# A change to a kernel

A Trainium2 kernel in raw Bass. Each change is traced through the code before it is run; then its result is given, and at the end why.

## The inputs

From the reference program:

~~~python
D_MODEL = 1024
BATCH = 1
SEQ = 2048
DEPTH = 1
HEAD_DIM = 64
MIX_WIDTH = D_MODEL
A_WIDTH = MIX_WIDTH // 4
A_HEADS = A_WIDTH // HEAD_DIM
CHUNK = 128
B_WIDTH = MIX_WIDTH // 2
B_HEADS = B_WIDTH // HEAD_DIM
B_KV_HEADS = B_HEADS // 4
KV_WIDTH = B_KV_HEADS * HEAD_DIM
WINDOW = 128
BLOCK = WINDOW
N_BUCKETS = 32
MAX_DISTANCE = 128
C_WIDTH = MIX_WIDTH - A_WIDTH - B_WIDTH
CONV_WIDTH = 31
IN_WIDTH = 2 * A_WIDTH + B_WIDTH + 2 * KV_WIDTH + 2 * C_WIDTH
N_EXPERTS = 32
N_GROUPS = 4
EXPERTS_PER_GROUP = N_EXPERTS // N_GROUPS
TOP_K = 2
D_EXPERT = D_MODEL // 2
MOE_BLOCK = 128
ALPHA = (2 * DEPTH) ** 0.25
BETA = (8 * DEPTH) ** -0.25
LN_EPS = 1e-5
ADA_SCALE = 0.2
NEG_INF = -1e30
kernel_name = 'hybrid_gmlp_swa_conformer_grouped_moe_encoder'
_drawn_inputs = setup_inputs
def setup_inputs(seed: int = 0) -> dict:
    key = jax.random.key(seed)
    ks = iter(jax.random.split(key, 40))
    def nrm(shape, s=1.0):
        return s * jax.random.normal(next(ks), shape, jnp.float32)
    L = DEPTH
    return {
        'x': nrm((BATCH, SEQ, D_MODEL)),
        'c': nrm((BATCH, D_MODEL)),
        'ada_w': nrm((L, D_MODEL, 6 * D_MODEL), ADA_SCALE * D_MODEL ** -0.5),
        'ada_b': nrm((L, 6 * D_MODEL), 0.02),
        'w_in': nrm((L, D_MODEL, IN_WIDTH), D_MODEL ** -0.5),
        'b_in': nrm((L, IN_WIDTH), 0.02),
        'gmlp_ln_g': 1.0 + nrm((L, A_WIDTH), 0.02),
        'gmlp_ln_b': nrm((L, A_WIDTH), 0.02),
        'gmlp_ws': nrm((L, A_HEADS, CHUNK, CHUNK), CHUNK ** -0.5),
        'gmlp_bs': 1.0 + nrm((L, A_HEADS, CHUNK), 0.02),
        'attn_sink': nrm((L, B_HEADS), 0.5),
        'conv_w': nrm((L, CONV_WIDTH, C_WIDTH), CONV_WIDTH ** -0.5),
        'conv_b': nrm((L, C_WIDTH), 0.02),
        'conv_ln_g': 1.0 + nrm((L, C_WIDTH), 0.02),
        'conv_ln_b': nrm((L, C_WIDTH), 0.02),
        'w_out': nrm((L, MIX_WIDTH, D_MODEL), BETA * MIX_WIDTH ** -0.5),
        'b_out': nrm((L, D_MODEL), 0.02),
        'ln_mix_g': 1.0 + nrm((L, D_MODEL), 0.02),
        'ln_mix_b': nrm((L, D_MODEL), 0.02),
        'w_gate': nrm((L, N_EXPERTS, D_MODEL, D_EXPERT), D_MODEL ** -0.5),
        'w_up': nrm((L, N_EXPERTS, D_MODEL, D_EXPERT), D_MODEL ** -0.5),
        'w_down': nrm((L, N_EXPERTS, D_EXPERT, D_MODEL), BETA * D_EXPERT ** -0.5),
        'ln_ffn_g': 1.0 + nrm((L, D_MODEL), 0.02),
        'ln_ffn_b': nrm((L, D_MODEL), 0.02),
        'rel_bias': nrm((N_BUCKETS, B_HEADS), 0.5),
        'router_w': nrm((D_MODEL, N_EXPERTS), D_MODEL ** -0.5),
        'router_bias': nrm((N_EXPERTS,), 0.01),
    }
def setup_inputs(seed=0):
    import zlib
    import numpy as np
    out = dict(_drawn_inputs(seed))
    spreads = {}
    factors = {'gmlp_ln_g': 3.631,
     'gmlp_ln_b': 4.599,
     'gmlp_bs': 3.406,
     'attn_sink': 8.0,
     'conv_ln_g': 3.731,
     'conv_ln_b': 6.593,
     'ln_ffn_g': 2.827,
     'ln_ffn_b': 2.91}
    for name, (base, spread) in spreads.items():
        noise = np.random.default_rng([zlib.crc32(name.encode()), seed]).standard_normal(out[name].shape)
        drawn = base * np.exp(spread * noise) if base else spread * noise
        out[name] = __import__('jax').numpy.asarray(drawn.astype(out[name].dtype))
    for name, factor in factors.items():
        out[name] = (out[name] * factor).astype(out[name].dtype)
    return out
~~~

## The kernel

This version passes the check below. Parts that the changes do not touch are left out, as marked.

~~~python
import math
from contextlib import ExitStack
import numpy as np
import concourse.bass as bass
from concourse import mybir
ALU = mybir.AluOpType
ACT = mybir.ActivationFunctionType
AX = mybir.AxisListType
F32 = mybir.dt.float32
F32R = mybir.dt.float32r
I32 = mybir.dt.int32
P = 128
D = 1024
SEQ = 2048
TILES = SEQ // P
DC = D // P
HD = 64
A_W, A_HEADS = 256, 4
B_W, B_HEADS, KV_HEADS = 512, 8, 2
C_W, TAPS = 256, 31
HALO = TAPS // 2
CC = C_W // P
# ... lines 23 to 29 left out
N_BUCKETS, MAX_DISTANCE = 32, 128
# ... lines 31 to 36 left out
HALF = 512
ROWS = 32
# ... lines 39 to 50 left out
GU_SLOTS, DOWN_SLOTS = 3, 2
GU_BY_ACT, GU_BY_DVE = (1, 3, 5, 7), (0, 2, 4, 6)
# ... lines 53 to 59 stand in the diff
                  ("group_tie", GROUPS * GROUPS), ("e_plus_1", E), ("e_from_32", E), ("block_starts", SLOTS - 1),
                  ("minus_half", 1), ("masked", 1), ("list_column", 2), ("gu_slot_steps", E), ("eps", 1),
# ... lines 62 to 100 left out
    half, exact = N_BUCKETS // 2, N_BUCKETS // 4
# ... lines 102 to 114 left out
    def one(self):
        self.n += 1
        return 1
# ... lines 118 to 126 left out
    if any(not isinstance(value, int) for _, value in waits):
        engine.wait_ge(*met)
    for sem, value in waits:
# ... lines 130 to 132 left out
GATE, VALUE, SGU_V, SGU_U, KEY, VAL, QUERY = range(7)
CHUNK_KINDS = ((GATE, VALUE), (GATE, VALUE), (SGU_V, SGU_V), (SGU_U, SGU_U), (KEY, VAL), (QUERY, QUERY),
               (QUERY, QUERY))
CHUNK_PAIRS = len(CHUNK_KINDS)
CHUNKS = 2 * CHUNK_PAIRS
PER_HALF = 4 * CHUNK_PAIRS
UNITS = 2 * PER_HALF
MACROS = SEQ // HALF
QPAIRS = B_HEADS // 2
EDGE = 32
SPAN = SEQ // 2
CONV_FIRST = (0, SPAN - EDGE // 2)
CONV_COUNT = (SPAN - EDGE // 2, SPAN + EDGE // 2)
LN_WINDOWS = (((0, 512), (512, 496)), ((0, 352), (352, 344), (696, 344)))
# ... lines 147 to 153 stand in the diff
    h, r = divmod(n, PER_HALF)
    return h, r // 4, r % 4 // 2, r % 2
# ... lines 156 to 161 stand in the diff
EMPTIED_BY_DVE = (VALUE, KEY, QUERY)
QUERY_CHUNKS = slice(2 * 5, 2 * 7)
MINUS_SCALE = -HD ** -0.5
def project_tokens(nc, io, keep, block):
    with ExitStack() as ctx:
        def sb(name, shape, dt=F32):
            return ctx.enter_context(nc.sbuf_tensor(name, shape, dt))
        def sem(name):
            keep["done_semaphores"].append(nc.alloc_semaphore(name=name))
            return keep["done_semaphores"][-1]
        const = keep["const"]
        C = {k: const[:, a:b] for k, (a, b) in CONST.items()}
        ident = C["identity"]
        k_all, v_all, carry = keep["k_all"], keep["v_all"], keep["carry"]
        x_raw = keep["x_raw"]
        x_hi = [sb(f"x_hi_{m}", [P, DC, HALF], F32R) for m in range(2)]
        x_lo = [sb(f"x_lo_{m}", [P, DC, HALF], F32R) for m in range(2)]
        w_raw = [sb(f"w_raw_{i}", [P, DC, P]) for i in range(2)]
        w_hi = [sb(f"w_hi_{i}", [P, DC, P], F32R) for i in range(2)]
        w_lo = [sb(f"w_lo_{i}", [P, DC, P], F32R) for i in range(2)]
        v_nat = sb("v_nat", [P, 4, A_W])
        val_T = sb("val_T", [P, HALF])
        ada_b_rows = sb("ada_b_rows", [P, 2, HALF])
        mod_rows = ada_b_rows
        g_ws = sb("g_ws", [P, A_HEADS, P])
        g_bs = sb("g_bs_rows", [P, A_HEADS, P])
        g_shift = sb("g_shift", [P, A_W])
        g_bias = sb("g_bias", [P, 2, P])
        g_gain = sb("g_gain", [P, 2])
        v_stat = sb("v_stat", [P, 4, 6])
        v_mean = sb("v_mean", [P, 4, 2])
# ... lines 193 to 199 stand in the diff
        gelu_v, gelu_u = sb("gelu_v", [P, 2, HALF]), sb("gelu_u", [P, 2, HALF])
        sig = sb("sig", [P, 2, HALF])
        tmp = sb("sgu_tmp", [P, 2, HALF])
        conv = sb("conv", [P, CC, SPAN + EDGE // 2])
        cat_stage = sb("cat_stage", [P, 2, 2, HALF])
        std = sb("conv_std", [P, SPAN + EDGE // 2])
        cw = sb("cw", [P, CC, TAPS + 3])
# ... lines 207 to 213 stand in the diff
                    conv[:, :, :].rearrange("p a b -> p (a b)")[:, 0:2 * D]]
        wo_stage = [x[:, :, :].rearrange("p a b -> p (a b)") for x in (gelu_v, v_nat)]
        wo_stage_hi = gelu_u[:, :, :].rearrange("p a b -> p (a b)")
        gain1 = tmp[:, :, :].rearrange("p a b -> p (a b)")
        ada_late = [x_raw[:, 4 * i:4 * i + 4, :].rearrange("p a b -> p (a b)") for i in range(2)]
        banks = [ctx.enter_context(nc.psum_tensor(f"proj_bank{b}", [P, HALF], F32)) for b in range(8)]
# ... lines 220 to 227 stand in the diff
            sem("late_used"), sem("rows_read"), sem("rows_ready"), sem("rows_stored"))
        toe_filled, toe_ready, toe_stored, toe_spread = (
# ... lines 230 to 234 left out
        bias_filled, bias_ready = sem("bias_filled"), sem("bias_ready")
        x_landed = [sem(f"x_landed_{i}") for i in range(4)]
        x_mod_act, x_mod_dve, x_high, x_low = sem("x_mod_act"), sem("x_mod_dve"), sem("x_high"), sem("x_low")
        w_landed = [sem(f"w_landed_{i}") for i in range(2)]
        w_high, w_low = sem("w_high"), sem("w_low")
        filled, act_emptied, dve_emptied, kq_high = (
# ... lines 241 to 246 left out
        conv_steps, dve_steps = sem("conv_steps"), sem("dve_steps")
# ... lines 248 to 251 left out
        cat_stored = [sem(f"cat_stored_{i}") for i in range(2)]
# ... lines 253 to 258 stand in the diff
            h, m = divmod(macro, 2)
# ... lines 260 to 274 left out
        def _(sp):
            sp.dma_start(ada_c[:, :], io["c"]).then_inc(consts_landed, 16)
            sp.dma_start(const[:, :], io["const"]).then_inc(consts_landed, 16)
# ... lines 278 to 287 stand in the diff
                    sp.wait_ge(w_low, c - 1)
                sp.dma_start(w_raw[side][:, :, :].rearrange("p a b -> p (a b)"), io["w_in"][2 * p + side]
                             ).then_inc(w_landed[side], 16)
            def load_x(macro, piece):
                sp.dma_start(x_raw[:, 2 * piece:2 * piece + 2, :].rearrange("p a b -> p (a b)"),
                             io["xT"][macro, :, 2 * HALF * piece:2 * HALF * (piece + 1)]
# ... lines 294 to 300 stand in the diff
            def store_cat(index, dst):
                sp.wait_ge(cat_low, index + 1)
                for hl in range(2):
                    sp.dma_start(dst(hl), cat_stage[:, index % 2, hl, 0:dst(hl).shape[-1]] if len(dst(hl).shape) == 2
                                 else cat_stage[:, index % 2, hl, :].rearrange("p (t c) -> p t c", c=P)
                                 ).then_inc(cat_stored[index % 2], 16)
# ... lines 307 to 315 left out
            def store_q(n):
                h, p, m, side = unit_of(n)
                at = units_up_to(n, (QUERY,)) - 1
                sp.wait_ge(dve_emptied, units_up_to(n, EMPTIED_BY_DVE))
                for hl in range(2):
# ... lines 321 to 333 stand in the diff
                h, p, m, side = unit_of(n)
# ... lines 335 to 350 stand in the diff
                if h == 0 and r == 20:
# ... lines 352 to 358 stand in the diff
                if h == 0 and r == 27:
                    for piece in range(4):
                        sp.wait_ge(x_low, 2 * DC + 2 * (piece + 1))
# ... lines 362 to 365 left out
                if h == 1 and r == 6:
                    sp.dma_start(keep["sink"][:, :], io["sink"]).then_inc(keep["band_landed"], 16)
                    sp.wait_ge(toe_spread, 16)
                    sp.wait_ge(x_low, DC * MACROS)
# ... lines 370 to 373 left out
                    for t in range(2):
                        for slot in range(2):
                            sp.wait_ge(q_stored[slot], 16 * units_up_to(PER_HALF - 1, (QUERY,)))
                        sp.dma_start(keep["q_tile"][:, t].rearrange("p a b c -> p (a b c)").bitcast(F32),
                                     io["q"][t].rearrange("p a b c -> p (a b c)")).then_inc(keep["q_landed"][t], 16)
            store_q(UNITS - 1)
# ... lines 380 to 403 stand in the diff
                    else:
                        pe.wait_ge(dve_emptied, units_up_to(n - 3, EMPTIED_BY_DVE))
                pe.wait_ge(w_low, chunk_of(h, p, side) + 1)
                for k in range(DC):
                    if p == 0 and side == 0:
                        pe.wait_ge(x_low, DC * macro + k + 1)
                    mm(bank[:, :], w_hi[side][:, k, :], x_hi[m][:, k, :], start=(k == 0), stop=False)
                    mm(bank[:, :], w_hi[side][:, k, :], x_lo[m][:, k, :], start=False, stop=False)
                    last = mm(bank[:, :], w_lo[side][:, k, :], x_hi[m][:, k, :], start=False, stop=(k == DC - 1))
                last.then_inc(filled, 1)
# ... lines 414 to 421 stand in the diff
                    last = mm(banks[ADA_BANK][32 * q:32 * q + 32, :], ada_silu[:, k:k + 1].to_broadcast([P, 32]),
                              ada_late[i % 2][:, q * HALF:(q + 1) * HALF], start=(k == 0), stop=(k == DC - 1))
                last.then_inc(late_used, 1)
            def transpose_sgu(macro):
                pe.wait_ge(act_emptied, units_up_to(PER_HALF * (macro // 2) + 9 + 2 * (macro % 2), EMPTIED_BY_ACT))
# ... lines 427 to 433 left out
                for i in range(4):
                    for c in range(2):
                        at = (i % 2) * A_W + c * P
                        last = tr(banks[V_BANKS[i // 2]][:, at:at + P], gelu_v[:, c, i * P:(i + 1) * P], ident)
                last.then_inc(vT_filled, 1)
            def mix(macro):
                pe.wait_ge(v_norm_ready, macro + 1)
                if macro > 0:
# ... lines 442 to 448 stand in the diff
                            head = 2 * c + hh
                            last = mm(banks[MIX_BANKS[c]][HD * hh:HD * hh + HD, i * P:(i + 1) * P],
                                      v_nat[:, i, head * HD:(head + 1) * HD], g_ws[:, head, :], start=True, stop=True)
                last.then_inc(mix_filled, 1)
            def transpose_val(macro):
                pe.wait_ge(act_emptied, units_up_to(PER_HALF * (macro // 2) + 17 + 2 * (macro % 2), EMPTIED_BY_ACT))
# ... lines 455 to 475 left out
            def conv_var(h):
                for w in range(len(LN_WINDOWS[h])):
                    n = LN_WINDOWS[h][w][1]
                    pe.wait_ge(sq_ready, windows_before(h, w) + 1)
                    for c in range(CC):
# ... lines 481 to 489 stand in the diff
                    transpose_sgu(2 * h)
# ... lines 491 to 506 left out
        def _(dve):
            tt, ts, stt, copy = (nc.vector.tensor_tensor, nc.vector.tensor_scalar, nc.vector.scalar_tensor_tensor,
                                 nc.vector.tensor_copy)
            steps = Count()
            steps.begin(0)
            def after():
                dve.wait_ge(dve_steps, steps.now())
            def low(out, raw, high):
                return tt(out, raw, high, ALU.subtract)
# ... lines 516 to 540 stand in the diff
                if CHUNK_KINDS[p][side] == QUERY:
                    stt(w_lo[side][:, :, :], w_raw[side][:, :, :], MINUS_SCALE, w_hi[side][:, :, :].bitcast(F32),
# ... lines 543 to 568 stand in the diff
                        done = CC * TAPS * h + TAPS * c + tap
# ... lines 570 to 575 stand in the diff
                        else:
# ... lines 577 to 580 left out
            def normalise_sgu(macro):
                dve.wait_ge(vT_filled, macro + 1)
                for i in range(4):
                    bank = banks[V_BANKS[i // 2]]
                    last = nc.vector.bn_stats(v_stat[:, i, :], bank[:, (i % 2) * A_W:(i % 2 + 1) * A_W])
                last.then_inc(dve_steps, steps.one())
# ... lines 587 to 644 left out
            def split_yc(h):
                for w in range(len(LN_WINDOWS[h])):
                    n = LN_WINDOWS[h][w][1]
                    for c in range(CC):
                        index = yc_index(h, w, c)
                        dve.wait_ge(cat_high, index + 1)
                        low(cat_stage[:, index % 2, 1, 0:n].bitcast(F32R), conv[:, c, conv_cols(h, w)],
                            cat_stage[:, index % 2, 0, 0:n]).then_inc(cat_low, 1)
            for h in range(2):
                taps = convolve(h)
# ... lines 655 to 661 stand in the diff
                        if h == 1 and p == 0 and m == 0:
# ... lines 663 to 669 stand in the diff
                            ).then_inc(dve_emptied, 1)
                    elif kind == KEY:
# ... lines 672 to 681 left out
                    if WO_AT <= n < WO_AT + 2 * WO_ROWS:
                        k, low_part = divmod(n - WO_AT, 2)
                        if low_part:
                            dve.wait_ge(wo_high, k + 1)
                            stage = wo_stage[k % 2]
                            low(stage.bitcast(F32R), stage, wo_stage_hi).then_inc(wo_low, 1)
# ... lines 688 to 695 left out
                    if m == 1 and next_pair(h, p)[0] < 2:
                        split_w(*next_pair(h, p), side)
# ... lines 698 to 705 stand in the diff
                        dve.wait_ge(rows_read, part + 1)
                        rows = slice(0, P // 2) if part == 0 else slice(0, P)
# ... lines 708 to 730 left out
            keep["invert"], keep["split_late_yc"] = invert, split_late_yc
# ... lines 732 to 745 stand in the diff
            def split_w(h, p, side):
# ... lines 747 to 776 stand in the diff
                act.wait_ge(val_filled, macro + 1)
                nc.scalar.copy(v_all[:, 4 * macro:4 * macro + 4, :].rearrange("p a b -> p (a b)"),
                               banks[VAL_BANK][:, :]).then_inc(val_emptied, 1)
            def high_ya(macro):
                for c in range(2):
                    index = ya_index(macro, c)
                    act.wait_ge(ya_ready, 2 * macro + c + 1)
                    if index >= 2:
                        act.wait_ge(cat_stored[index % 2], 32 * (index // 2))
                    nc.scalar.copy(cat_stage[:, index % 2, 0, :].bitcast(F32R), gelu_u[:, c, :]).then_inc(cat_high, 1)
# ... lines 787 to 790 left out
            def root(h):
                for w in range(len(LN_WINDOWS[h])):
                    act.wait_ge(var_filled, windows_before(h, w) + 1)
                    af(std[:, conv_cols(h, w)], banks[LN_BANKS[h][w]][:, 0:LN_WINDOWS[h][w][1]], ACT.Sqrt,
                       bias=C["eps"]).then_inc(std_ready, 1)
# ... lines 796 to 810 left out
            def late_silu(w):
                cols, n, at = conv_cols(1, w), LN_WINDOWS[1][w][1], windows_before(1, w)
                act.wait_ge(norm_ready, at + 1)
                for c in range(CC):
                    last = af(conv[:, c, cols], conv[:, c, cols], ACT.Silu, bias=cw[:, c, TAPS + 2:TAPS + 3],
                              scale=cw[:, c, TAPS + 1:TAPS + 2])
# ... lines 817 to 820 left out
                else:
                    act.wait_ge(vT_filled, MACROS)
                    act.wait_ge(cat_low, N_STAGED)
                    act.wait_ge(dve_emptied, units_up_to(PER_HALF + 7, EMPTIED_BY_DVE))
                act.wait_ge(silu_ready, at + 1)
                for c in range(CC):
                    nc.scalar.copy(late_cat[CC * w + c][:, 0, 0:n].bitcast(F32R), conv[:, c, cols]
                                   ).then_inc(late_cat_high, 1)
# ... lines 829 to 840 stand in the diff
                        act.wait_ge(vT_filled, macro)
# ... lines 842 to 869 stand in the diff
                    split_w(*next_pair(h, p), side)
                if WO_AT <= n < WO_AT + 2 * WO_ROWS and (n - WO_AT) % 2 == 0:
                    k = (n - WO_AT) // 2
                    act.wait_ge(wo_scaled, k + 1)
                    if k > 0:
# ... lines 875 to 882 stand in the diff
                    for k in range(DC):
                        split_x(2, k)
                if h == 0 and r == 27:
                    for k in range(DC):
                        modulate(3, k)
                        act.wait_ge(x_mod_act, BEFORE_X2 + DC + k + 1)
# ... lines 889 to 945 left out
        def sb(name, shape, dt=F32):
            return ctx.enter_context(nc.sbuf_tensor(name, shape, dt))
        def sem(name):
            return ctx.enter_context(nc.semaphore(name))
        const = keep["const"]
        C = {k: const[:, a:b] for k, (a, b) in CONST.items()}
        ident = C["identity"]
# ... lines 953 to 1001 left out
        S = [ctx.enter_context(nc.psum_tensor(f"psum_scores{g}", [P, HALF], F32)) for g in range(2)]
# ... lines 1003 to 1013 left out
        x_landed = [sem(f"x_tile_landed_{i}") for i in range(2)]
# ... lines 1015 to 1290 left out
            def low(out, raw, high):
                return tt(out, raw, high, ALU.subtract)
# ... lines 1293 to 1351 left out
            def modulate(t):
                dve.wait_ge(xn_ready, t + 1)
                if t > 0:
                    dve.wait_ge(h2_stored, 16 * t)
                    dve.wait_ge(h2T_filled, 2 * t)
                tt(h2[:, :], xn[:, :], h2_gain[:, :], ALU.mult).then_inc(h2_steps, 1)
                dve.wait_ge(h2_steps, t + 1)
                tt(h2[:, :], h2[:, :], h2_shift[:, :], ALU.add).then_inc(h2_ready, 1)
# ... lines 1360 to 1403 left out
                def after():
                    dve.wait_ge(router_steps, n.now())
# ... lines 1406 to 1512 left out
                def after():
                    dve.wait_ge(table_steps, made.now())
# ... lines 1515 to 1764 left out
        def sb(name, shape, dt=F32):
            return ctx.enter_context(nc.sbuf_tensor(name, shape, dt))
# ... lines 1767 to 1776 left out
        def sb(name, shape, dt=F32):
            return ctx.enter_context(nc.sbuf_tensor(name, shape, dt))
        def sem(name):
            return ctx.enter_context(nc.semaphore(name))
        const = keep["const"]
        C = {k: const[:, a:b] for k, (a, b) in CONST.items()}
        ident = C["identity"]
# ... lines 1784 to 1788 left out
        xT = sb("xT", [P, DC, ROWS])
# ... lines 1790 to 1830 left out
        def blocks(engine, but=0):
# ... lines 1832 to 2169 left out
def build(nc, io):
    with ExitStack() as ctx:
# ... lines 2172 to 2188 left out
        with ExitStack() as mixing:
            keep["k_all"] = mixing.enter_context(nc.sbuf_tensor("k_all", [P, 2, SEQ], F32R))
            keep["v_all"] = mixing.enter_context(nc.sbuf_tensor("v_all", [P, TILES, KV_W], F32))
            keep["x_raw"] = mixing.enter_context(nc.sbuf_tensor("x_raw", [P, DC, HALF], F32))
            keep["q_tile"] = mixing.enter_context(nc.sbuf_tensor("q_tile", [P, 2, QPAIRS, 2, P], F32R))
            keep["band_landed"] = mixing.enter_context(nc.semaphore("band_landed"))
            keep["q_landed"] = [mixing.enter_context(nc.semaphore(f"q_landed_{i}")) for i in range(2)]
# ... lines 2196 to 2199 left out
def kernel(**inputs):
# ... lines 2201 to 2227 left out
    arrays = {
        "const": const,
        "onehot": onehot,
# ... lines 2231 to 2238 stand in the diff
        "b_in": columns(a["b_in"][0][in_order]),
        "g_gain": columns(a["gmlp_ln_g"][0]),
# ... lines 2241 to 2260 left out
    io = {k: nc.dram_tensor(f"in_{k}", v.shape, mybir.dt.from_np(v.dtype), kind="ExternalInput").ap()
          for k, v in arrays.items()}
# ... lines 2263 to 2265 left out
    io["h2"] = nc.dram_tensor("h2_kept", (TILES + PAD_TILES, P, D), F32, kind="Internal").ap()
# ... lines 2267 to 2282 left out
~~~

## The check

Each version is built for the chip and then run in the instruction-level simulator with its race detector on. The run must end, and the outputs must be finite and agree with the reference within bounds. A version can fail by a data race, a semaphore race, a deadlock, NaN or inf, wrong values, a read of memory that it has not written, or a refusal by the build. The simulator fills memory that was never written with NaN and refuses most reads of bytes that still belong to an earlier tile.

## Change 1, to the kernel above

~~~diff
--- before.py
+++ after.py
@@ -53,7 +53,8 @@
 DOWN_BY_ACT, DOWN_BY_DVE = (1, 3), (0, 2)
 ADA_COLS = 6 * D // P
 ADA_PARTS, ADA_RING = 3, 4
-N_PARAMS = 7
+N_PARAMS = 6
+N_CONSTS = 6
 CONST = {}
 _at = 0
 for _name, _n in (("identity", P), ("ones", P), ("mean_c", P), ("earlier", P), ("expert_tie", E * EPG),
@@ -147,7 +148,9 @@
 LN_BANKS = ((7, 4), (7, 3, 6))
 TAPS_AT = {4: 3, 5: 3, 6: 3, 7: 3, 8: 4, 9: 4, 10: 2, 11: 3, 12: 1, 13: 2, 14: 3, 15: 2, 16: 4, 17: 4, 18: 3, 19: 4,
            20: 3, 21: 4, 22: 4, 23: 3}
-ADA_AT = 2
+ADA_AT = 4
+FIRST = (0, 2, 1, 3)
+ADA_AHEAD = 2
 WO_AT = 17
 WO_ROWS = DC + 1
 def unit_of(n):
@@ -156,6 +159,10 @@
 def kind_of(n):
     _, p, _, side = unit_of(n)
     return CHUNK_KINDS[p][side]
+def filled_by(n):
+    return FIRST.index(n) + 1 if n < len(FIRST) else n + 1
+def bank_of(n):
+    return 3 if n == 3 else n % 3
 def units_up_to(n, kinds):
     return sum(kind_of(i) in kinds for i in range(n + 1))
 EMPTIED_BY_ACT = (GATE, SGU_V, SGU_U, VAL)
@@ -193,7 +200,7 @@
         v_var, v_rstd = sb("v_var", [P, 4]), sb("v_rstd", [P, 4])
         ada_c, ada_sig, ada_silu = sb("ada_c", [P, DC]), sb("ada_sig", [P, DC]), sb("ada_silu", [P, DC])
         ada_b = sb("ada_b_sb", [P, 2 * DC])
-        mod, mod1 = sb("mod", [P, 2 * DC]), sb("mod1", [P, 2 * DC])
+        mod = sb("mod", [P, 2 * DC])
         relb = sb("relb", [N_BUCKETS + 1, B_HEADS])
         q_stage = sb("q_stage", [P, 2, 2, HALF])
         y_win = sb("y_win", [P, CC, EDGE + SPAN + EDGE // 2])
@@ -207,7 +214,8 @@
         b_in = sb("b_in_cols", [P, CHUNKS])
         onehot = v_nat[0:N_BUCKETS + 1, 0:2, :].rearrange("p a b -> p (a b)")
         toe = v_nat[0:B_HEADS, 2:4, :].rearrange("p a b -> p (a b)")
-        ada_sum = [gelu_v[:, :, :].rearrange("p a b -> p (a b)"), gelu_u[:, :, :].rearrange("p a b -> p (a b)")]
+        ada_rows = gelu_v[:, 0, 0:2 * P]
+        x_next = [tmp[:, 0, :], tmp[:, 1, :], gelu_u[:, 0, :], gelu_u[:, 1, :]]
         ada_ring = [q_stage[:, :, :, :].rearrange("p a b c -> p (a b c)"),
                     cat_stage[:, :, :, :].rearrange("p a b c -> p (a b c)"),
                     y_win[:, :, :].rearrange("p a b -> p (a b)")[:, 0:2 * D],
@@ -220,8 +228,8 @@
         V_BANKS, MIX_BANKS, VAL_BANK, ADA_BANK = (3, 4), (5, 6), 3, 7
         consts_landed, params_landed = sem("consts_landed"), sem("params_landed")
         ada_landed = [sem(f"ada_landed_{i}") for i in range(ADA_RING)]
-        ada_used, ada_summed, mod_ready, mod1_ready = (
-            sem("ada_used"), sem("ada_summed"), sem("mod_ready"), sem("mod1_ready"))
+        ada_used, ada_copied, ada_summed, mod_ready = (
+            sem("ada_used"), sem("ada_copied"), sem("ada_summed"), sem("mod_ready"))
         ada_sig_ready, ada_silu_ready = sem("ada_sig_ready"), sem("ada_silu_ready")
         late_landed = [sem(f"ada_late_landed_{i}") for i in range(2)]
         late_used, rows_read, rows_ready, rows_stored = (
@@ -253,6 +261,10 @@
         q_bias_ready = sem("q_bias_ready")
         late_cat = [cat_stage[:, 0], cat_stage[:, 1], gelu_v, gelu_u, tmp, sig]
         late_cat_high, late_cat_low, yc_stored = sem("late_cat_high"), sem("late_cat_low"), sem("yc_stored")
+        def x_at(macro, k):
+            return 2 * k + macro + 1 if macro < 2 else DC * macro + k + 1
+        def raw_x(macro, k):
+            return x_next[k % 4] if macro == 1 else x_raw[:, k, :]
         def windows_before(h, w):
             return sum(len(LN_WINDOWS[i]) for i in range(h)) + w
         def ya_index(macro, c):
@@ -278,10 +290,16 @@
             sp.dma_start(ada_b[:, :], io["ada_b"]).then_inc(consts_landed, 16)
             sp.dma_start(relb[:, :], io["relb"]).then_inc(consts_landed, 16)
             sp.dma_start(onehot, io["onehot"]).then_inc(consts_landed, 16)
-            for k in range(DC):
+            def load_ada(k):
                 if k >= ADA_RING:
                     sp.wait_ge(ada_used, k - ADA_RING + 1)
                 sp.dma_start(ada_ring[k % ADA_RING], io["ada_w"][k]).then_inc(ada_landed[k % ADA_RING], 16)
+            def load_pair(k):
+                if k >= 4:
+                    sp.wait_ge(x_low, x_at(1, k - 4))
+                for macro in range(2):
+                    sp.dma_start(raw_x(macro, k), io["xT"][macro, :, HALF * k:HALF * (k + 1)]
+                                 ).then_inc(x_landed[k % 4], 16)
             def load_w(h, p, side):
                 c = chunk_of(h, p, side)
                 if c >= 2:
@@ -294,7 +312,7 @@
                              ).then_inc(x_landed[piece], 16)
             def load_late(i):
                 if i < 2:
-                    sp.wait_ge(x_low, DC + 4 * (i + 1))
+                    sp.wait_ge(x_low, x_at(0, 4 * i + 3))
                 else:
                     sp.wait_ge(late_used, i - 1)
                 sp.dma_start(ada_late[i % 2], io["ada_w"][DC + i]).then_inc(late_landed[i % 2], 16)
@@ -321,13 +339,20 @@
                     sp.dma_start(io["q"][8 * h + 4 * m:8 * h + 4 * m + 4, :, 2 * (p - 5) + side, hl, :].rearrange(
                         "t p n -> p t n"), q_stage[:, at % 2, hl, :].rearrange("p (t c) -> p t c", c=P)
                         ).then_inc(q_stored[at % 2], 16)
+            load_ada(0)
             load_w(0, 0, 0)
+            load_ada(1)
             load_w(0, 0, 1)
-            for piece in range(4):
-                load_x(0, piece)
-            for piece in range(4):
-                sp.wait_ge(x_low, 2 * (piece + 1))
-                load_x(1, piece)
+            for k in range(DC):
+                if k + ADA_AHEAD < DC:
+                    load_ada(k + ADA_AHEAD)
+                load_pair(k)
+            sp.dma_start(g_ws[:, :, :], io["g_ws"]).then_inc(params_landed, 16)
+            sp.dma_start(g_bs[:, :, :], io["g_bs"]).then_inc(params_landed, 16)
+            sp.dma_start(g_gain[:, :], io["g_gain"]).then_inc(params_landed, 16)
+            sp.dma_start(g_shift[:, :], io["g_shift"]).then_inc(params_landed, 16)
+            sp.dma_start(cw[:, :, :], io["cw"]).then_inc(params_landed, 16)
+            sp.dma_start(ada_b_rows[:, :, :], io["ada_b_rows"]).then_inc(params_landed, 16)
             sp.wait_ge(toe_ready, 1)
             sp.dma_start(io["toe_row"], toe).then_inc(toe_stored, 16)
             for n in range(UNITS):
@@ -335,16 +360,16 @@
                 r = n % PER_HALF
                 if m == 0 and next_pair(h, p)[0] < 2:
                     load_w(*next_pair(h, p), side)
-                if h == 0 and r < 2 * DC:
-                    load_late(r)
+                if h == 0 and ADA_AT - 2 <= r < ADA_AT - 2 + 2 * DC:
+                    load_late(r - ADA_AT + 2)
                 if n > 0 and kind_of(n - 1) == QUERY:
                     store_q(n - 1)
                 if r == 14:
                     store_ya(2 * h)
                 if r == 16:
                     store_ya(2 * h + 1)
-                if h == 0 and r in (11, 19):
-                    part = 0 if r == 11 else 1
+                if h == 0 and r in (13, 21):
+                    part = 0 if r == 13 else 1
                     sp.wait_ge(rows_ready, part + 1)
                     sp.dma_start(io["mods"][2 * part:2 * part + 2, :].rearrange("a (b n) -> (a b) n", n=HALF),
                                  mod_rows[0:P:32, part, :]).then_inc(rows_stored, 16)
@@ -352,7 +377,7 @@
                     sp.wait_ge(toe_stored, 16)
                     sp.dma_start(io["toe"].ap(), io["toe_row"].unsqueeze(1).to_broadcast([B_HEADS, P, 4 * P])
                                  ).then_inc(toe_spread, 16)
-                if h == 0 and r == 17:
+                if h == 0 and r == 19:
                     for piece in range(4):
                         sp.wait_ge(late_used, 2 * DC - 1 + piece // 2)
                         load_x(2, piece)
@@ -380,24 +405,56 @@
         @block.tensor
         def _(pe):
             mm, tr = nc.tensor.matmul, nc.tensor.transpose
-            pe.wait_ge(consts_landed, 16 * 5)
+            pe.wait_ge(consts_landed, 16 * N_CONSTS)
             mm(banks[4][0:B_HEADS, :], relb[:, :], onehot, start=True, stop=True).then_inc(toe_filled, 1)
-            pe.wait_ge(params_landed, 16 * N_PARAMS)
-            for c in range(2):
-                for hh in range(2):
-                    rows, head = slice(HD * hh, HD * hh + HD), 2 * c + hh
-                    out = banks[5][rows, c * P:(c + 1) * P]
-                    mm(out, g_shift[:, head * HD:(head + 1) * HD], g_ws[:, head, :], start=True, stop=False)
-                    last = mm(out, ident[:, 0:1].to_broadcast([P, HD]), g_bs[:, head, :], start=False, stop=True)
-            last.then_inc(bias_filled, 1)
-            pe.wait_ge(ada_used, DC)
-            for at in range(2 * DC):
-                last = mm(banks[6][:, at:at + 1], ada_sum[at // DC][:, (at % DC) * P:(at % DC + 1) * P],
-                          C["ones"][:, 0:1], start=True, stop=True)
-            last.then_inc(ada_summed, 1)
+            pe.wait_ge(ada_silu_ready, 1)
+            def sum_ada(k):
+                pe.wait_ge(ada_landed[k % ADA_RING], 16 * (k // ADA_RING + 1))
+                for j in range(DC):
+                    q = j % 4
+                    last = mm(banks[ADA_BANK][32 * q:32 * q + 32, 0:2 * P], ada_silu[:, j:j + 1].to_broadcast([P, 32]),
+                              ada_ring[k % ADA_RING][:, 2 * P * j:2 * P * (j + 1)], start=(j < 4), stop=(j >= 4))
+                last.then_inc(ada_used, 1)
+            def turn_ada(k):
+                pe.wait_ge(ada_copied, k + 1)
+                for part in range(2):
+                    last = mm(banks[6][:, 2 * k + part:2 * k + part + 1], ada_rows[:, part * P:(part + 1) * P],
+                              C["mean_c"][:, 0:1], start=True, stop=True)
+                last.then_inc(ada_summed, 1)
+            def project_first(k):
+                for n in (0, 1, 2, 3) if k < DC - 1 else FIRST:
+                    _, _, m, side = unit_of(n)
+                    bank = banks[bank_of(n)]
+                    if k == 0 and m == 0:
+                        pe.wait_ge(w_low, side + 1)
+                    if side == 0:
+                        pe.wait_ge(x_low, x_at(m, k))
+                    mm(bank[:, :], w_hi[side][:, k, :], x_hi[m][:, k, :], start=(k == 0), stop=False)
+                    mm(bank[:, :], w_hi[side][:, k, :], x_lo[m][:, k, :], start=False, stop=False)
+                    last = mm(bank[:, :], w_lo[side][:, k, :], x_hi[m][:, k, :], start=False, stop=(k == DC - 1))
+                    if k == DC - 1:
+                        last.then_inc(filled, 1)
+            for k in range(ADA_AHEAD):
+                sum_ada(k)
+                turn_ada(k)
+            for k in range(DC):
+                if k + ADA_AHEAD < DC:
+                    sum_ada(k + ADA_AHEAD)
+                project_first(k)
+                if k + ADA_AHEAD < DC:
+                    turn_ada(k + ADA_AHEAD)
+            def shift_bias():
+                pe.wait_ge(params_landed, 16 * N_PARAMS)
+                for c in range(2):
+                    for hh in range(2):
+                        rows, head = slice(HD * hh, HD * hh + HD), 2 * c + hh
+                        out = banks[5][rows, c * P:(c + 1) * P]
+                        mm(out, g_shift[:, head * HD:(head + 1) * HD], g_ws[:, head, :], start=True, stop=False)
+                        last = mm(out, ident[:, 0:1].to_broadcast([P, HD]), g_bs[:, head, :], start=False, stop=True)
+                last.then_inc(bias_filled, 1)
             def project(n):
                 h, p, m, side = unit_of(n)
-                macro, bank = 2 * h + m, banks[n % 3]
+                macro, bank = 2 * h + m, banks[bank_of(n)]
                 if n >= 3:
                     if kind_of(n - 3) in EMPTIED_BY_ACT:
                         pe.wait_ge(act_emptied, units_up_to(n - 3, EMPTIED_BY_ACT))
@@ -414,8 +471,6 @@
             def sum_late(i):
                 part, k = divmod(i, DC)
                 pe.wait_ge(late_landed[i % 2], 16 * (i // 2 + 1))
-                if i == 0:
-                    pe.wait_ge(ada_silu_ready, 1)
                 if i == DC:
                     pe.wait_ge(rows_read, 1)
                 for q in range(4):
@@ -442,7 +497,7 @@
                     pe.wait_ge(mix_emptied, 2 * macro)
                 else:
                     pe.wait_ge(bias_ready, 1)
-                    pe.wait_ge(mod_ready, 1)
+                    pe.wait_ge(mod_ready, DC)
                 for c in range(2):
                     for i in range(4):
                         for hh in range(2):
@@ -481,9 +536,11 @@
                         last = mm(banks[LN_BANKS[h][w]][:, 0:n], C["mean_c"], y_win[:, c, conv_cols(h, w)],
                                   start=(c == 0), stop=(c == CC - 1))
                     last.then_inc(var_filled, 1)
-            for n in range(UNITS):
+            for n in range(len(FIRST), UNITS):
                 project(n)
                 h, r = divmod(n, PER_HALF)
+                if n == 6:
+                    shift_bias()
                 if h == 0 and ADA_AT <= r < ADA_AT + 2 * DC:
                     sum_late(r - ADA_AT)
                 if r == 10:
@@ -516,25 +573,17 @@
             dve.wait_ge(ada_sig_ready, 1)
             tt(ada_silu[:, :], ada_c[:, :], ada_sig[:, :], ALU.mult).then_inc(ada_silu_ready, 1)
             dve.wait_ge(ada_silu_ready, 1)
-            for k in range(DC):
-                dve.wait_ge(ada_landed[k % ADA_RING], 16 * (k // ADA_RING + 1))
-                if k > 0:
-                    dve.wait_ge(ada_used, k)
-                for half in range(2):
-                    piece = ada_ring[k % ADA_RING][:, half * D:(half + 1) * D]
-                    if k == 0:
-                        last = ts(ada_sum[half], piece, ada_silu[:, 0:1], None, ALU.mult)
-                    else:
-                        last = stt(ada_sum[half], piece, ada_silu[:, k:k + 1], ada_sum[half], ALU.mult, ALU.add)
-                last.then_inc(ada_used, 1)
-            nc.vector.memset(y_win[:, :, 0:EDGE], 0.0).then_inc(dve_steps, steps.one())
-            nc.vector.memset(y_win[:, :, EDGE + SPAN:], 0.0).then_inc(dve_steps, steps.one())
+            dve.wait_ge(consts_landed, 16 * N_CONSTS)
+            ts(ada_b[:, DC:2 * DC], ada_b[:, DC:2 * DC], 1.0, None, ALU.add).then_inc(dve_steps, steps.one())
             nc.vector.memset(carry[:, :], 0.0).then_inc(dve_steps, steps.one())
-            dve.wait_ge(ada_summed, 1)
-            tt(mod[:, :], banks[6][:, 0:2 * DC], ada_b[:, :], ALU.add).then_inc(mod_ready, 1)
-            dve.wait_ge(mod_ready, 1)
-            ts(mod1[:, :], mod[:, :], 1.0, None, ALU.add).then_inc(mod1_ready, 1)
-            dve.wait_ge(mod1_ready, 1)
+            after()
+            def copy_ada(k):
+                dve.wait_ge(ada_used, k + 1)
+                copy(ada_rows, banks[ADA_BANK][:, 0:2 * P]).then_inc(ada_copied, 1)
+            def finish_mod(k):
+                dve.wait_ge(ada_summed, k + 1)
+                stt(mod[:, :].rearrange("p (s k) -> p s k", s=2)[:, :, k], banks[6][:, 2 * k:2 * k + 2], C_W / 32,
+                    ada_b[:, :].rearrange("p (s k) -> p s k", s=2)[:, :, k], ALU.mult, ALU.add).then_inc(mod_ready, 1)
             def split_w(h, p, side):
                 c = chunk_of(h, p, side)
                 dve.wait_ge(w_high, c + 1)
@@ -543,26 +592,31 @@
                         ALU.mult, ALU.subtract).then_inc(w_low, 1)
                 else:
                     low(w_lo[side][:, :, :], w_raw[side][:, :, :], w_hi[side][:, :, :].bitcast(F32)).then_inc(w_low, 1)
-            def modulate(macro, k):
-                dve.wait_ge(x_landed[k // 2], 16 * (macro + 1))
-                ts(x_raw[:, k, :], x_raw[:, k, :], mod1[:, DC + k:DC + k + 1], mod[:, k:k + 1], ALU.mult, ALU.add
+            def modulate_next(k):
+                dve.wait_ge(x_landed[k % 4], 32 * (k // 4 + 1))
+                dve.wait_ge(mod_ready, k + 1)
+                ts(raw_x(1, k), raw_x(1, k), mod[:, DC + k:DC + k + 1], mod[:, k:k + 1], ALU.mult, ALU.add
                    ).then_inc(x_mod_dve, 1)
             def split_x(macro, k):
-                dve.wait_ge(x_high, DC * macro + k + 1)
-                low(x_lo[macro % 2][:, k, :], x_raw[:, k, :], x_hi[macro % 2][:, k, :].bitcast(F32)
+                dve.wait_ge(x_high, x_at(macro, k))
+                low(x_lo[macro % 2][:, k, :], raw_x(macro, k), x_hi[macro % 2][:, k, :].bitcast(F32)
                     ).then_inc(x_low, 1)
-            def first_x(macro):
-                for k in range(1, DC, 2):
-                    modulate(macro, k)
-                    split_x(macro, k - 1)
-                    split_x(macro, k)
+            copy_ada(0)
+            finish_mod(0)
+            copy_ada(1)
             split_w(0, 0, 0)
-            first_x(0)
             split_w(0, 0, 1)
-            dve.wait_ge(bias_filled, 1)
-            copy(g_bias[:, :, :].rearrange("p a b -> p (a b)"), banks[5][:, 0:2 * P]).then_inc(bias_ready, 1)
-            first_x(1)
-            dve.wait_ge(params_landed, 16 * N_PARAMS)
+            for k in range(DC):
+                modulate_next(k)
+                split_x(0, k)
+                split_x(1, k)
+                if k + ADA_AHEAD < DC:
+                    copy_ada(k + ADA_AHEAD)
+                if k + 1 < DC:
+                    finish_mod(k + 1)
+            dve.wait_ge(ada_used, DC)
+            nc.vector.memset(y_win[:, :, 0:EDGE], 0.0).then_inc(dve_steps, steps.one())
+            nc.vector.memset(y_win[:, :, EDGE + SPAN:], 0.0).then_inc(dve_steps, steps.one())
             def convolve(h):
                 for c in range(CC):
                     for tap in range(TAPS):
@@ -570,6 +624,7 @@
                         out = conv[:, c, 0:CONV_COUNT[h]]
                         if tap == 0:
                             after()
+                            dve.wait_ge(params_landed, 16 * N_PARAMS)
                             dve.wait_ge(dve_emptied, units_up_to(PER_HALF * h + 4 * c + 3, EMPTIED_BY_DVE))
                             ts(out, y_source(h, c, 0), cw[:, c, 0:1], cw[:, c, TAPS:TAPS + 1], ALU.mult, ALU.add
                                ).then_inc(conv_steps, 1)
@@ -655,7 +710,7 @@
                 for r in range(PER_HALF):
                     n = PER_HALF * h + r
                     _, p, m, side = unit_of(n)
-                    macro, kind, bank = 2 * h + m, kind_of(n), banks[n % 3]
+                    macro, kind, bank = 2 * h + m, kind_of(n), banks[bank_of(n)]
                     chunk = 2 * p + side
                     bias = b_in[:, chunk:chunk + 1]
                     if kind == VALUE:
@@ -663,7 +718,7 @@
                             dve.wait_ge(var_filled, len(LN_WINDOWS[0]))
                             copy(y_win[:, :, 0:EDGE], y_win[:, :, SPAN:SPAN + EDGE]).then_inc(dve_steps, steps.one())
                             after()
-                        dve.wait_ge(filled, n + 1)
+                        dve.wait_ge(filled, filled_by(n))
                         dve.wait_ge(act_emptied, units_up_to(n - 1, EMPTIED_BY_ACT))
                         at = EDGE + HALF * m
                         stt(y_win[:, p, at:at + HALF], bank[:, :], bias, sig[:, m, :], ALU.add, ALU.mult
@@ -698,8 +753,11 @@
                     if h == 1 and r == 0:
                         for k in range(DC):
                             split_x(3, k)
-                    if h == 0 and r in (9, 18):
-                        part = 0 if r == 9 else 1
+                    if n == 6:
+                        dve.wait_ge(bias_filled, 1)
+                        copy(g_bias[:, :, :].rearrange("p a b -> p (a b)"), banks[5][:, 0:2 * P]).then_inc(bias_ready, 1)
+                    if h == 0 and r in (11, 20):
+                        part = 0 if r == 11 else 1
                         dve.wait_ge(late_used, DC * (part + 1))
                         tt(mod_rows[:, part, :], banks[ADA_BANK][:, :], ada_b_rows[:, part, :], ALU.add
                            ).then_inc(rows_read, 1)
@@ -732,14 +790,8 @@
         @block.scalar
         def _(act):
             af = nc.scalar.activation
-            act.dma_start(b_in[:, :], io["b_in"]).then_inc(params_landed, 16)
-            act.dma_start(g_ws[:, :, :], io["g_ws"]).then_inc(params_landed, 16)
-            act.dma_start(g_bs[:, :, :], io["g_bs"]).then_inc(params_landed, 16)
-            act.dma_start(g_gain[:, :], io["g_gain"]).then_inc(params_landed, 16)
-            act.dma_start(g_shift[:, :], io["g_shift"]).then_inc(params_landed, 16)
-            act.dma_start(cw[:, :, :], io["cw"]).then_inc(params_landed, 16)
-            act.dma_start(ada_b_rows[:, :, :], io["ada_b_rows"]).then_inc(params_landed, 16)
-            act.wait_ge(consts_landed, 16 * 5)
+            act.dma_start(b_in[:, :], io["b_in"]).then_inc(consts_landed, 16)
+            act.wait_ge(consts_landed, 16 * N_CONSTS)
             af(ada_sig[:, :], ada_c[:, :], ACT.Sigmoid).then_inc(ada_sig_ready, 1)
             act.wait_ge(toe_filled, 1)
             nc.scalar.mul(toe, banks[4][0:B_HEADS, :], -1.0).then_inc(toe_ready, 1)
@@ -747,30 +799,28 @@
                 c = chunk_of(h, p, side)
                 act.wait_ge(w_landed[side], 16 * (c // 2 + 1))
                 if c >= 2:
-                    act.wait_ge(filled, PER_HALF * (c - 2 >= CHUNKS) + 4 * ((c - 2) % CHUNKS // 2) + 2 + side + 1)
+                    act.wait_ge(filled, filled_by(PER_HALF * (c - 2 >= CHUNKS) + 4 * ((c - 2) % CHUNKS // 2) + 2 + side))
                 if CHUNK_KINDS[p][side] == QUERY:
                     nc.scalar.mul(w_hi[side][:, :, :], w_raw[side][:, :, :], MINUS_SCALE).then_inc(w_high, 1)
                 else:
                     nc.scalar.copy(w_hi[side][:, :, :], w_raw[side][:, :, :]).then_inc(w_high, 1)
             def modulate(macro, k):
-                act.wait_ge(x_landed[k // 2], 16 * (macro + 1))
+                act.wait_ge(x_landed[k // 2], 64 + 16 * (macro - 1))
                 af(x_raw[:, k, :], x_raw[:, k, :], ACT.Identity, bias=mod[:, k:k + 1],
-                   scale=mod1[:, DC + k:DC + k + 1]).then_inc(x_mod_act, 1)
+                   scale=mod[:, DC + k:DC + k + 1]).then_inc(x_mod_act, 1)
             def split_x(macro, k):
-                nc.scalar.copy(x_hi[macro % 2][:, k, :], x_raw[:, k, :]).then_inc(x_high, 1)
-            def first_x(macro):
-                for k in range(0, DC, 2):
-                    modulate(macro, k)
-                    act.wait_ge(x_mod_act, DC // 2 * macro + k // 2 + 1)
-                    split_x(macro, k)
-                    act.wait_ge(x_mod_dve, DC // 2 * macro + k // 2 + 1)
-                    split_x(macro, k + 1)
+                nc.scalar.copy(x_hi[macro % 2][:, k, :], raw_x(macro, k)).then_inc(x_high, 1)
             split_w(0, 0, 0)
             split_w(0, 0, 1)
-            act.wait_ge(mod1_ready, 1)
-            first_x(0)
-            first_x(1)
-            act.wait_ge(params_landed, 16 * N_PARAMS)
+            for k in range(DC):
+                act.wait_ge(mod_ready, k + 1)
+                act.wait_ge(x_landed[k % 4], 32 * (k // 4 + 1))
+                af(x_raw[:, k, :], x_raw[:, k, :], ACT.Identity, bias=mod[:, k:k + 1],
+                   scale=mod[:, DC + k:DC + k + 1]).then_inc(x_mod_act, 1)
+                act.wait_ge(x_mod_act, k + 1)
+                split_x(0, k)
+                act.wait_ge(x_mod_dve, k + 1)
+                split_x(1, k)
             nc.scalar.mul(b_in[:, QUERY_CHUNKS], b_in[:, QUERY_CHUNKS], MINUS_SCALE).then_inc(q_bias_ready, 1)
             BEFORE_X2 = DC
             def keep_val(macro):
@@ -829,12 +879,12 @@
             for n in range(UNITS):
                 h, p, m, side = unit_of(n)
                 r = n % PER_HALF
-                kind, bank, macro = kind_of(n), banks[n % 3], 2 * h + m
+                kind, bank, macro = kind_of(n), banks[bank_of(n)], 2 * h + m
                 bias = b_in[:, 2 * p + side:2 * p + side + 1]
                 if kind == GATE:
                     if n >= 4:
                         act.wait_ge(dve_emptied, units_up_to(n - 3 if p == 1 else n - PER_HALF + 5, EMPTIED_BY_DVE))
-                    act.wait_ge(filled, n + 1)
+                    act.wait_ge(filled, filled_by(n))
                     af(sig[:, m, :], bank[:, :], ACT.Sigmoid, bias=bias).then_inc(act_emptied, 1)
                 elif kind == SGU_V:
                     if macro > 0:
@@ -842,28 +892,28 @@
                     if macro == 2:
                         act.wait_ge(wo_hi_stored, 16 * WO_ROWS)
                         act.wait_ge(wo_lo_stored[0], 16 * (WO_ROWS - WO_ROWS // 2))
-                    act.wait_ge(filled, n + 1)
+                    act.wait_ge(filled, filled_by(n))
                     af(gelu_v[:, side, :], bank[:, :], ACT.Gelu_apprx_tanh, bias=bias).then_inc(act_emptied, 1)
                 elif kind == SGU_U:
                     if macro > 0:
                         act.wait_ge(cat_low, ya_index(macro - 1, side) + 1)
-                    act.wait_ge(filled, n + 1)
+                    act.wait_ge(filled, filled_by(n))
                     af(gelu_u[:, side, :], bank[:, :], ACT.Gelu_apprx_tanh, bias=bias).then_inc(act_emptied, 1)
                 elif kind == KEY:
-                    act.wait_ge(filled, n + 1)
+                    act.wait_ge(filled, filled_by(n))
                     af(k_all[:, 0, HALF * macro:HALF * (macro + 1)], bank[:, :], ACT.Identity, bias=bias
                        ).then_inc(kq_high, 1)
                 elif kind == VAL:
                     if macro > 0:
                         act.wait_ge(val_filled, macro)
-                    act.wait_ge(filled, n + 1)
+                    act.wait_ge(filled, filled_by(n))
                     af(val_T[:, :], bank[:, :], ACT.Identity, bias=bias).then_inc(act_emptied, 1)
                 elif kind == QUERY:
                     act.wait_ge(q_bias_ready, 1)
                     at = units_up_to(n, (QUERY,)) - 1
                     if at >= 2:
                         act.wait_ge(q_stored[at % 2], 32 * (at // 2))
-                    act.wait_ge(filled, n + 1)
+                    act.wait_ge(filled, filled_by(n))
                     af(q_stage[:, at % 2, 0, :].bitcast(F32R), bank[:, :], ACT.Identity, bias=bias
                        ).then_inc(kq_high, 1)
                 if m == 1 and next_pair(h, p)[0] < 2:
@@ -875,8 +925,8 @@
                         act.wait_ge(wo_hi_stored, 16 * k)
                     nc.scalar.copy(wo_stage_hi.bitcast(F32R) if k < DC else wo_stage_hi, wo_stage[k % 2]
                                    ).then_inc(wo_high, 1)
-                if h == 0 and r in (20, 21):
-                    for k in range(DC // 2 * (r - 20), DC // 2 * (r - 19)):
+                if h == 0 and r in (22, 23):
+                    for k in range(DC // 2 * (r - 22), DC // 2 * (r - 21)):
                         modulate(2, k)
                 if h == 0 and r == 25:
                     act.wait_ge(x_mod_act, BEFORE_X2 + DC)
@@ -2231,8 +2281,9 @@
         "x": x.reshape(TILES, P, D),
         "xT": x.reshape(MACROS, HALF, DC, P).transpose(0, 3, 2, 1).reshape(MACROS, P, DC * HALF),
         "c": a["c"].reshape(DC, P).T,
-        "ada_w": a["ada_w"][0].reshape(DC, P, ADA_PARTS, 2 * D).transpose(2, 0, 1, 3).reshape(
-            ADA_PARTS * DC, P, 2 * D),
+        "ada_w": np.concatenate([
+            a["ada_w"][0][:, 0:2 * D].reshape(DC, P, 2, DC, P).transpose(3, 1, 0, 2, 4).reshape(DC, P, 2 * D),
+            a["ada_w"][0][:, 2 * D:].reshape(DC, P, ADA_PARTS - 1, 2 * D).transpose(2, 0, 1, 3).reshape(-1, P, 2 * D)]),
         "ada_b": a["ada_b"].reshape(ADA_COLS, P).T[:, 0:2 * DC],
         "ada_b_rows": np.broadcast_to(late_b.transpose(1, 0, 2)[:, None], (4, P // 4, 2, HALF)).reshape(P, 2, HALF),
         "w_in": a["w_in"][0][:, in_order].reshape(DC, P, CHUNKS, P).transpose(2, 1, 0, 3).reshape(CHUNKS, P, DC * P),
~~~

### Trace

1. The hunks in order.
- Constants: `N_PARAMS` 6, `N_CONSTS` 6, `ADA_AT` 4, `FIRST`, `ADA_AHEAD`, and helpers `filled_by`, `bank_of`.
- Buffers: `mod1` and `ada_sum` go; `ada_rows` (in `gelu_v`) and `x_next` (in `tmp` and `gelu_u`) come. Semaphore `ada_copied` replaces `mod1_ready`; `x_at` and `raw_x` are added.
- SP: `load_ada` and `load_pair` interleave, parameter loads move here, and the late loads shift by two units.
- PE: `sum_ada` (bank 7), `turn_ada` (bank 6), `project_first` (banks 0 to 3), `shift_bias` (bank 5) at n = 6.
- DVE: `copy_ada`, `finish_mod`, `modulate_next`, later memsets, a parameter wait in `convolve`, the bias copy at n = 6.
- ACT: `b_in` joins the constants, new first loop, `filled_by` waits, `modulate(2)` at r 22 and 23.
- Host: new `ada_w` order.

2. Does the arithmetic of the modulation hold? The host layout for step k puts column j*256 + part*128 + i at `ada_w` row j*128 + p. `sum_ada` slices `2 * P * j:2 * P * (j + 1)` against `ada_silu[:, j:j+1]`, which matches. Quadrant q adds j = q and j = q + 4, with `start=(j < 4)`. Each quadrant is its own zero region, as the Trainium skill's PSUM page states, so the four starts do not clear one another. Each quadrant holds 32 copies of its partial sum. `turn_ada` contracts 128 rows with `mean_c`; with 1/C_W as its value this gives 32/256 of the sum, and `C_W / 32` = 8 restores it. The fill of `mean_c` is left out, but its use as a mean fits. `ada_b[:, DC:]` receives +1 once, followed by `after()`, so `mod[:, DC+k]` already is 1 + scale. The late blocks remain at index DC + i. Values agree.

3. Does bank 7 or `ada_rows` get overwritten early? `sum_ada(1)` stands behind `turn_ada(0)`, which waits `ada_copied` 1. `copy_ada(1)` waits `ada_used` 2, raised after `turn_ada(0)`; the skill's tensor page has matmuls complete in program order. In the loop `sum_ada(k+2)` follows `turn_ada(k+1)`. `sum_late(0)` follows `turn_ada(7)`, hence the eighth copy. Closed.

4. Is bank 6 guarded? DVE runs `copy_ada(2)` and then `finish_mod(1)`; PE's `turn_ada(2)` waits only `ada_copied` 3. So `finish_mod(1)`, reading columns 2 and 3, has no semaphore before PE writes columns 4 and 5. The bytes are disjoint, but bank and quadrants are shared, which the PSUM page names as a collision if simultaneous. When can they coincide? `x_low` 2 comes from `split_x(1, 0)`, just before `copy_ada(2)` on DVE. PE on that signal still has units 2 and 3 of `project_first(0)`: six matmuls of 512 columns, about 1.3 µs at 2.4 GHz by the skill's isolated gap. DVE needs a 256-column PSUM copy, about 0.4 µs, and a two-column op, about 0.13 µs. A PE that arrives late only widens the gap; `ada_used` 3 was raised before those projections. The same shape recurs up to `turn_ada(7)` against `finish_mod(6)`. An overlap in time is not expected, yet order is by pace alone. This stays a live risk if disjoint columns of one bank are judged by ordering.

5. Do the x counts agree? `load_pair` gives two increments of 16, so 32 for k = 0 to 3 and 64 for 4 to 7; both waits use `32 * (k // 4 + 1)`, a full total for both DMAs. `load_pair(4)` waits `x_low` 2, meaning `x_next[0]` has been read by both engines. Macro 2 waits 64 + 16 = 80 and macro 3 waits 96. `x_at`: 1, 2 at k = 0; 7, 8 at k = 3; 15, 16 at k = 7; macro 2 starts at 17. ACT and DVE split in that same order. `load_late(0)` waits 7 (chunks 0 to 3 of `x_raw` read), `load_late(1)` waits 15. `x_mod_act` ends at 8 = `BEFORE_X2`. Counts agree.

6. Do `FIRST` and the banks work? At k = 7 the order is 0, 2, 1, 3, so `filled` becomes 1, 2, 3, 4 and `filled_by(1)` is 3, `filled_by(2)` is 2. The side-0 weight split waits 2 and side-1 waits 4, each after its last reader. Unit 3 uses bank 3. `project(6)` writes bank 0, last filled by unit 0, but waits for unit 3's DVE emptying; DVE's unit 3 itself waits `act_emptied` through unit 2, which covers unit 0. The same wait empties bank 3 before `transpose_sgu(0)` at r = 10. Closed.

7. Can the prologue lock? PE's `turn_ada(k+2)` needs DVE's copy after `split_x(1, k)`, which needs ACT and `mod_ready` k+1. `finish_mod(k+1)` needs `turn_ada(k+1)`, issued one PE trip earlier. SP's `load_ada(4)` waits `ada_used` 1, `load_ada(7)` waits 4, met in PE trip 1; `load_pair(7)` waits `x_low` 8 from trip 3. ACT's toe copy waits `toe_filled`, first on PE. No cycle appears.

8. Are moved reads covered? Parameters: six SP loads, `N_PARAMS` 6. Their waits stand in `shift_bias` and at tap 0 of `convolve`, due from unit 4, ahead of `ada_b_rows` at r = 11. Constants: five on SP plus `b_in` on ACT make 96; ACT, DVE and PE all wait for it. Memsets of `y_win` follow `ada_used` 8, so ring slot 2 is free. `bias_ready` comes after PE's unit 6 and before `mix` needs it. `mix` waits `mod_ready` 8 before bank 6 returns to use.

9. Does the late shift hold? `sum_late(7)` runs at r = 11, where DVE reads part 0; `sum_late(8)` at r = 12 waits `rows_read` 1. `sum_late(15)` runs at r = 19, DVE reads at 20, SP stores at 21. `load_x(2)` at r = 19 waits `late_used` 15 and 16, and ACT modulates at 22. Conv statistics in bank 7 need taps through r = 23, behind the read at 20. Closed.

10. Weighing: values, counts and progress hold. The riskiest new access is PE's `turn_ada(k+2)` on bank 6 beside DVE's `finish_mod(k+1)`; bytes are closed by the disjoint `2 * k + part` columns, and time by the six projections in front of it, not by a semaphore. Forecast: the run likely passes, with a bank conflict as the leading alternative.

Verdict before the run: it passes the check (chance of passing: 60 in 100).

### Result

The version failed with a data race.

~~~text
PsumBankConflict: PSUM bank conflict (core 0): PE WRITE(proj_bank6) and the earlier DVE READ(proj_bank6) both use PSUM bank 6, partitions 0-31, and nothing orders them: the earlier instruction is DVE instruction #13 and engine PE is only synchronized with DVE instructions through #12.
Prior Instruction I-2168 : DVE TensorScalarPtr wait:S[ada_summed]>=2 out=[dt.float32@mod_set+1:[[16, 128], [8, 2]]] in=[dt.float32@proj_bank6_set+2:[[512, 128], [1, 2]], 8, dt.float32@ada_b_sb_set+1:[[16, 128], [8, 2]]] op0=AluOpType.mult reverse0=False op1=AluOpType.add reverse1=False apply_transpose=False is_tensor_scalar_addr=False is_scalar_tensor_tensor=True is_tensor_tensor_scan=False negate_second_output=False  update:S[mod_ready]++1
Current Instruction I-354 :  PE Matmult wait:S[ada_copied]>=3 out=[dt.float32@proj_bank6_set+4:[[512, 128], [1, 1]]] in=[dt.float32@const_set+256:[[1270, 128], [1, 1]], dt.float32@gelu_v_set:[[1024, 128], [1, 128]]] start_tensor_calc=True stop_tensor_calc=True tile_size=(128, 128) tile_position=(0, 0) 
~~~

## Trying a fix

Step 4 found this fault. The PE write at `proj_bank6_set+4` is `turn_ada(2)`, waiting only `ada_copied` 3; DVE #13, on `ada_summed` 2, is `finish_mod(1)`. PE is synchronized through #12, `copy_ada(2)`. Every `turn_ada(k)` needs `finish_mod(k - 1)` counted: `mod_ready` k.

~~~diff
--- before.py
+++ after.py
@@ -418,4 +418,6 @@
             def turn_ada(k):
                 pe.wait_ge(ada_copied, k + 1)
+                if k > 0:
+                    pe.wait_ge(mod_ready, k)
                 for part in range(2):
                     last = mm(banks[6][:, 2 * k + part:2 * k + part + 1], ada_rows[:, part * P:(part + 1) * P],
~~~

`mod_ready` k is raised by `finish_mod(k - 1)`, so each read of bank 6 ends before the next `turn_ada` writes there. No cycle arises: `finish_mod(k - 1)` needs only `turn_ada(k - 1)`, earlier on PE, and `copy_ada(k)`, whose `sum_ada(k)` also stands earlier. Counts and space are unchanged. The remaining risk is a later fault, hidden so far, in the shifted late rows or in left-out lines; a pass is more likely. Chance of passing: 80 in 100.

The patched version passed the check.

The run confirms that waiting for `mod_ready` k before `turn_ada(k)` cures the conflict; the patched version was not run on a chip. The cause's "Every `turn_ada(k)`" is false: `turn_ada(0)` has no earlier read, and `turn_ada(1)` was already ordered by `copy_ada(1)`. The forecast's "needs only" omits the `split_w`, `modulate_next` and `split_x` calls ahead of every `finish_mod` call after the first; from k = 2 on `copy_ada(k)` stands behind the same calls, so the old wait of `turn_ada(k)` already needed them. For k = 1 the need of `copy_ada(k)` does not hold: `finish_mod(0)` stands ahead of `copy_ada(1)`. Nothing of the change is given up.

## Why change 1 failed

The deciding rule, in the message and on the PSUM page of the Trainium skill, is bank and quadrant, not address: different addresses in one bank and quadrant still collide. Before the change all columns were written ahead of one `ada_summed`, DVE read them once, and `mix` waited for `mod_ready` before bank 6 was written again.

The skill says hardware neither arbitrates nor stalls, so simultaneous accesses would do harm on a chip; whether this pair meets there is not run and unclear.

The trace in hindsight. Step 4 reached the exact pair and said that `finish_mod(1)` "has no semaphore before PE writes columns 4 and 5". It then discounted that by a timing estimate, and step 10 closed the bytes by "the disjoint `2 * k + part` columns" and the time by the same estimate. Both closures fail: disjoint addresses are no protection within a bank and quadrant, and the check asks for an order, not a pace. The estimate also applied the skill's bf16 matmul gap to F32R operands, and step 10 wrote "six projections" where step 4 had six matmuls of two units. Placing `copy_ada(k + ADA_AHEAD)` beside `finish_mod(k + 1)` in the printed loop settles the failure before any run. Keeping the conflict as the leading alternative was sound; the verdict of a pass was wrong.

To carry over. When two engines use one PSUM bank and quadrant in turn, check that semaphores, directly or through a chain, order the last earlier access of the one before the next access of the other; disjoint columns and expected pace do not order the two.
